# A change to a kernel

A Trainium2 kernel in Tile. Each change is traced through the code before it is run; then its result is given, and at the end why.

## The inputs

From the reference program:

~~~python
D_MODEL = 1024
BATCH = 1
SEQ = 1024
DEPTH = 1
DEC_BATCH = 8
DEC_SEQ = 1
PAST_LEN = 8192
PAGE_SIZE = 128
RMS_EPS = 1e-6
SC_DIM = D_MODEL
SC_WIDTH = 3
SSM_D_INNER = 2 * D_MODEL
SSM_HEAD_DIM = 64
SSM_HEADS = SSM_D_INNER // SSM_HEAD_DIM
SSM_STATE = 128
SSM_GROUPS = 4
SSM_CONV = 4
SSM_CHUNK = 128
SSM_CONV_DIM = SSM_D_INNER + 2 * SSM_GROUPS * SSM_STATE
MEM_LEN = 256
ATTN_HEADS = 4
ATTN_HEAD_DIM = D_MODEL // ATTN_HEADS
ATTN_DIM = ATTN_HEADS * ATTN_HEAD_DIM
N_BRANCHES = 3
FFN_HIDDEN = ((8 * D_MODEL // 3 + 255) // 256) * 256
IN_SIZES = (SC_DIM, SC_DIM, SC_DIM, SSM_D_INNER, SSM_CONV_DIM, SSM_HEADS, ATTN_DIM, N_BRANCHES * D_MODEL)
IN_COLS = sum(IN_SIZES)
kernel_name = 'hybrid_gated_conv_ssd_memattn_step'
~~~

The reference program's inputs, by name, type and shape:

~~~text
x_prompt: float32 [1, 1024, 1024]
x_sample: float32 [8, 1, 1024]
mem_prompt: float32 [1, 256, 1024]
cache_mem_k: float32 [1, 8, 256, 4, 256]
cache_mem_v: float32 [1, 8, 256, 4, 256]
state_conv: float32 [1, 8, 2, 1024]
state_ssm_conv: float32 [1, 8, 3, 3072]
state_ssm: float32 [1, 8, 32, 64, 128]
norm_mix_w: float32 [1, 1024]
w_in: float32 [1, 1024, 12320]
sc_conv_w: float32 [1, 3, 1024]
w_sc_out: float32 [1, 1024, 1024]
ssm_conv_w: float32 [1, 4, 3072]
ssm_conv_b: float32 [1, 3072]
ssm_dt_bias: float32 [1, 32]
ssm_a_log: float32 [1, 32]
ssm_d: float32 [1, 32]
ssm_norm_w: float32 [1, 2048]
w_ssm_out: float32 [1, 2048, 1024]
norm_mem_w: float32 [1, 1024]
w_mem_k: float32 [1, 1024, 1024]
w_mem_v: float32 [1, 1024, 1024]
w_attn_o: float32 [1, 1024, 1024]
w_merge_o: float32 [1, 1024, 1024]
norm_ffn_w: float32 [1, 1024]
w_ffn_gate: float32 [1, 1024, 2816]
w_ffn_up: float32 [1, 1024, 2816]
w_ffn_down: float32 [1, 2816, 1024]
norm_final_w: float32 [1024]
~~~

## The kernel

This version passes the check below. Parts that the changes do not touch are left out, as marked.

~~~python
from collections import deque
from contextlib import ExitStack, nullcontext
import concourse.bass as bass
import concourse.tile as tile
from concourse import mybir
from concourse.masks import make_identity
from concourse._compat import with_exitstack
F32 = mybir.dt.float32
F32R = mybir.dt.float32r
AF = mybir.ActivationFunctionType
ALU = mybir.AluOpType
AX = mybir.AxisListType
PSUM = bass.MemoryType.PSUM
DRAM = bass.MemoryType.DRAM
P = 128
D = 1024
T = 1024
NS = 8
TT = T + NS
# ... lines 20 to 23 left out
KD = D // P
# ... lines 25 to 34 left out
C_SCB, C_SCC, C_SCX, C_Z, C_XBC, C_DT, C_Q, C_G = 0, 1024, 2048, 3072, 5120, 8192, 8224, 9248
@with_exitstack
def tile_kernel(ctx: ExitStack, tc, a, o):
    nc = tc.nc
    V, S, G, PE, SY = nc.vector, nc.scalar, nc.gpsimd, nc.tensor, nc.sync
# ... lines 40 to 59 left out
    def flat(ps):
        return ps[:, :, :CW]
    def t3(t, lo=0):
        return t[:, lo : lo + TT].rearrange("p (n c) -> p n c", n=NCH)
# ... lines 64 to 102 left out
    class Step:
        def __init__(self, src, name, run):
            self.src, self.name, self.run = src, name, run
        def __call__(self):
            self.run()
    def run_next(*queues):
        q = [f for d in queues for f in d]
        (queues[0] or queues[-1]).popleft()
        if len(q) > 1 and isinstance(q[1], Step):
# ... lines 112 to 122 left out
    def ev_tile(name, shape=(P, TT + 4), dt=F32):
        return ev.tile(list(shape), dt, tag="ev", name=name)
# ... lines 125 to 130 left out
    pend = deque()
    def tick():
        if pend:
            f = pend.popleft()
            if f is not None:
                f()
    def flush():
        while pend:
            tick()
    pace = [3, 0.0]
    seam, owed = [], []
    def gemm(w, acts, name, width=P, off=0):
        hi, lo = w
        ps = mm_ps(name)
        nk = len(acts)
        n = int(pace[0] + pace[1])
        pace[1] += pace[0] - n
# ... lines 148 to 164 left out
    def wblock(w, col):
        return w[:, col : col + P].rearrange("(k p) c -> p k c", p=P)
# ... lines 167 to 174 left out
    def st_raw(src, name):
        raw = wp.tile([P, 1024], F32, tag="raw", name=name)
        in_turn("raw", SY.dma_start(raw.rearrange("p (k c) -> p k c", k=KD), src))
# ... lines 178 to 227 left out
    def strassen(src1, src2, forms, nm, sums, outs, early=None, after_t3=None, ready=None, hook=None):
# ... lines 229 to 235 left out
        o11, o12, o21, o22 = outs()
# ... lines 237 to 288 left out
    xT_d = dram("xT_d", [KD, P, TT])
# ... lines 290 to 292 left out
    gt_d = dram("gt_d", [24, P, TT])
    mg_d = dram("mg_d", [KD, P, TT])
    yr_d = dram("yr_d", [KD, P, TT])
    yg_d = dram("yg_d", [KD, P, TT])
# ... lines 297 to 299 left out
    x2_d = dram("x2_d", [KD, P, TT])
# ... lines 301 to 313 left out
    w_in = a["w_in"][0]
# ... lines 315 to 320 left out
    xn = [(act_tile("ah", f"xnh{k}"), act_tile("al", f"xnl{k}")) for k in range(KD)]
    xw = [act_tile(("ah", "al")[k % 2], f"xw{k}", F32) for k in range(KD)]
    ps_dt, ps_b0 = mm_ps("ps_dt"), mm_ps("ps_B0")
    with tc.tile_pool(name="p0", bufs=1) as p0:
# ... lines 325 to 355 left out
        ps = sm_ps("ps_prm")
# ... lines 357 to 361 left out
        w_dt = weights(wblock(w_in, C_DT), "wdt")
        w_b0 = weights(wblock(w_in, C_XBC + 16 * P), "wB0")
# ... lines 364 to 401 left out
        def first_products(g3, k):
# ... lines 403 to 405 left out
            for ps, (wh, wl) in ((ps_dt, w_dt), (ps_b0, w_b0)):
                PE.matmul(ps[:, g3, :CW], wh[:, ks], ah[:, cw], start=(k == 0), stop=False)
                PE.matmul(ps[:, g3, :CW], wh[:, ks], al[:, cw], start=False, stop=False)
                PE.matmul(ps[:, g3, :CW], wl[:, ks], ah[:, cw], start=False, stop=(k == KD - 1))
# ... lines 410 to 412 left out
        for g3 in range(3):
            c, n_all = span(g3)
            for k in range(KD):
# ... lines 416 to 425 left out
        for k in range(KD):
# ... lines 427 to 456 left out
    V.tensor_scalar(t3(dtr), flat(ps_dt)[:HEADS], bias, None, op0=ALU.add)
# ... lines 458 to 465 left out
        ps = sm_ps("ps_dtT")
# ... lines 467 to 491 left out
        ps = sm_ps("ps_ac")
# ... lines 493 to 515 left out
            hs = slice(g * HPG, (g + 1) * HPG)
            for d, t in ((ac_d, act_), (ea_d, eat_)):
                SY.dma_start(d[g].rearrange("c h p -> h c p"), t[hs].rearrange("h (c p) -> h c p", p=P))
    def dt_sample():
        esm = pd_.tile([NS, HEADS], F32, tag="esm", name="esm")
        S.activation(esm, da[:NS, 8, :], AF.Exp)
        exp2 = pd_.tile([16, 2], F32, tag="exp2", name="exp2")
        SY.dma_start(exp2, a["ssm_d"].rearrange("l (t two) -> (l t) two", two=2))
        ex = pd_.tile([16, 2, 64], F32, tag="ex", name="ex")
        V.tensor_copy(ex, bc(exp2.unsqueeze(2), [16, 2, 64]))
        ps = sm_ps("ps_ex")
        for i in range(4):
            exs = pd_.tile([NS, 1024], F32, tag="wide", bufs=2, name=f"exs{i}")
            val = dtT[:NS, 8, :] if i < 2 else esm
            hv = val[:, (i % 2) * 16 : (i % 2) * 16 + 16]
            V.tensor_copy(exs.rearrange("b (h r) -> b h r", r=64), bc(hv.unsqueeze(2), [NS, 16, 64]))
            for j in range(8):
                PE.transpose(
                    ps[:, (i * 8 + j) * NS : (i * 8 + j + 1) * NS], exs[:, j * P : (j + 1) * P], ident[:NS, :NS]
                )
        PE.transpose(ps[:, 256:272], ex.rearrange("t a b -> t (a b)"), ident[:16, :16])
        V.tensor_copy(dts.rearrange("p t b -> p (t b)"), ps[:, :128])
        V.tensor_copy(es.rearrange("p t b -> p (t b)"), ps[:, 128:256])
        V.tensor_copy(dpar, ps[:, 256:272])
    def proj(col, name):
        return gemm(weights(wblock(w_in, col), "w" + name), xn, "ps_" + name)
    def conv(acc, u, hist, key, ct, nt, taps, bias):
        w = [par(key, j * nt + ct) for j in range(taps)]
        hv = hist[:, ct, :].rearrange("p (b j) -> p b j", j=taps - 1)
        ap_s = acc[:, T:TT]
        if bias is None:
            S.activation(acc[:, :T], u[:, 0:T], AF.Copy, scale=w[0])
            V.tensor_scalar(ap_s, hv[:, :, 0], w[0], None, op0=ALU.mult)
        else:
            S.activation(acc[:, :T], u[:, 0:T], AF.Identity, scale=w[0], bias=bias)
            V.tensor_scalar(ap_s, hv[:, :, 0], w[0], bias, op0=ALU.mult, op1=ALU.add)
        for j in range(1, taps - 1):
            V.scalar_tensor_tensor(acc[:, :T], u[:, j : j + T], w[j], acc[:, :T], op0=ALU.mult, op1=ALU.add)
            V.scalar_tensor_tensor(ap_s, hv[:, :, j], w[j], ap_s, op0=ALU.mult, op1=ALU.add)
        j = taps - 1
        V.scalar_tensor_tensor(acc[:, :TT], u[:, j : j + TT], w[j], acc[:, :TT], op0=ALU.mult, op1=ALU.add)
    def sc_pairs(ct):
        accs = []
        for i in (ct, ct + 1):
            o = []
            def outs(i=i, o=o):
                o.extend([pa_["u"](f"c{i}"), pa_["u"](f"su{i}")])
                u = o[1][:, 2 : 2 + TT]
                return o[0][:, HS[0]], o[0][:, HS[1]], None, u[:, HS[1]]
            pa = strassen(
                wblock(w_in, C_SCC + i * P), wblock(w_in, C_SCX + i * P), xforms, f"C{i}", pa_["s"], outs
            )
            c, u = o
            G.memset(u[:, 0:2], 0.0)
            ux = u[:, 2 : 2 + TT]
            V.scalar_tensor_tensor(h3(ux[:, HS[0]]), pa, -1.0, h3(c[:, HS[0]]), op0=ALU.mult, op1=ALU.mult)
            V.tensor_mul(ux[:, HS[1]], ux[:, HS[1]], c[:, HS[1]])
            G.tensor_copy(tail_sc[:, 0, :, i], u[:, T : T + 10])
            acc = ev_tile(f"sacc{i}")
            conv(acc, u, h_sc, "scw", i, 8, 3, None)
            accs.append(acc)
        o = []
        pend.extend([steps.popleft() for _ in range(2)])
        def outs():
            o.extend([pa_["u"](f"b{ct}"), pa_["u"](f"b{ct + 1}")])
            return o[0][:, HS[0]], o[0][:, HS[1]], None, o[1][:, HS[1]]
        pa = strassen(
            wblock(w_in, C_SCB + ct * P), wblock(w_in, C_SCB + (ct + 1) * P), xforms, f"B{ct}", pa_["s"], outs
        )
        a1, a2 = (t[:, :TT] for t in accs)
        V.tensor_mul(a1, a1, o[0][:, :TT])
        SY.dma_start(sc_d[ct], a1)
        V.scalar_tensor_tensor(h3(a2[:, HS[0]]), pa, -1.0, h3(a2[:, HS[0]]), op0=ALU.mult, op1=ALU.mult)
        V.tensor_mul(a2[:, HS[1]], a2[:, HS[1]], o[1][:, HS[1]])
        SY.dma_start(sc_d[ct + 1], a2)
    def q_step(i):
        def s():
            ps = proj(C_Q + i * P, f"q{i}")
            t = ev_tile(f"q{i}")
            S.copy(t3(t), flat(ps))
# ... lines 596 to 608 stand in the diff
        acc = ev_tile("a" + name)
        conv(acc, u, h_xc, "xcw", ct, 24, 4, par("scb", ct))
        S.activation(acc[:, :TT], acc[:, :TT], AF.Silu)
        if ct < 16:
            G.tensor_tensor(dts[:, ct, :], acc[:, T:TT], dts[:, ct, :], op=ALU.mult)
        else:
            G.tensor_copy(bcs[:, ct % 4, :, ct // 20], acc[:, T:TT])
        S.dma_start(xs_d[ct], acc[:, :TT])
    def xbc_tile(ct, name, ps=None, w=None):
        if ps is None:
            ps = gemm(w, xn, "ps_" + name)
        u = ev_tile("u" + name)
        S.copy(t3(u, 3), flat(ps))
        xbc_conv(ct, u, name)
    def xbc_pair(c1, c2, after_t3=None):
        us = []
        def outs():
            us.extend([pa_["u"](f"u{c1}"), pa_["u"](f"u{c2}")])
            return us[0][:, 3 : 3 + HT], us[0][:, 3 + HT : 3 + TT], None, us[1][:, 3 + HT : 3 + TT]
        pa = strassen(
            wblock(w_in, C_XBC + c1 * P), wblock(w_in, C_XBC + c2 * P), xforms, f"X{c1}", pa_["s"], outs,
            after_t3=after_t3,
        )
        xbc_conv(c1, us[0], f"x{c1}")
        S.activation(h3(us[1][:, 3 : 3 + HT]), pa, AF.Copy, scale=-1.0)
        xbc_conv(c2, us[1], f"x{c2}")
    def z_step(i):
        ps = proj(C_Z + i * P, f"z{i}")
        t = ev_tile(f"z{i}")
        S.activation(t3(t), flat(ps), AF.Silu)
        S.dma_start(zs_d[i], t[:, :TT])
    def plain_pair(col, dst, i, nm, func, hook=None, after_t3=None):
        os = []
        def outs():
            os.extend([pa_["u"](f"{nm}{i}"), pa_["u"](f"{nm}{i + 1}")])
            return os[0][:, HS[0]], os[0][:, HS[1]], None, os[1][:, HS[1]]
        pa = strassen(
            wblock(w_in, col + i * P), wblock(w_in, col + (i + 1) * P), xforms, f"{nm}{i}", pa_["s"], outs,
            hook=hook, after_t3=after_t3,
        )
        S.activation(os[0][:, :TT], os[0][:, :TT], func)
        S.dma_start(dst[i], os[0][:, :TT])
        S.activation(os[1][:, HS[1]], os[1][:, HS[1]], func)
        S.activation(h3(os[1][:, HS[0]]), pa, func, scale=-1.0)
        S.dma_start(dst[i + 1], os[1][:, :TT])
    def z_pair(i, hook=None):
        plain_pair(C_Z, zs_d, i, "Z", AF.Silu, hook)
    def gate_pair(i, after_t3=None):
        plain_pair(C_G, gt_d, i, "G", AF.Sigmoid, None, after_t3)
    ssd = ExitStack()
    pool = {}
    def b3(t, n):
        return t.rearrange("p (a b) -> p a b", a=n)
    def sp_tile(shape, tag, name, bufs=2, at="ssd"):
        return pool[at].tile(shape, F32, tag=tag, bufs=bufs, name=name)
    def bc_rows():
        ps = sm_ps("psbc")
        PE.transpose(ps[: 8 * NS, :P], bcs.rearrange("p g b w -> p (g b w)"), ident)
        t = ev_tile("bcr", (8 * NS, P))
        S.copy(t, ps[: 8 * NS, :P])
        SY.dma_start(bc_d.rearrange("g b w p -> (g b w) p"), t)
    def s_rows(t, g, b):
        h = t[0, b, g * HPG : (g + 1) * HPG]
        return h.rearrange("h p n -> (h p) n").rearrange("(t q) n -> q t n", q=P)
    samp = {}
    def s_load(p):
        g, b = divmod(2 * p, NS)
        if p % 2 == 0:
            samp["r"] = ev_tile(f"sr{p}")
            rows_ = bc_d[g, b : b + 4].rearrange("b w p -> (b w p)")
            SY.dma_start(samp["r"][:, :1024], rows_.unsqueeze(0).to_broadcast([P, 1024]))
        samp[p] = act_tile(("ah", "al")[p % 2], f"st{p}", F32), samp["r"]
        for i in range(2):
            SY.dma_start(b3(samp[p][0][:, 512 * i : 512 * i + 512], 4), s_rows(a["state_ssm"], g, b + i))
    def s_step(n):
        g, b = divmod(n, NS)
        t, r = samp[n // 2]
        st = b3(t[:, 512 * (n % 2) : 512 * (n % 2) + 512], 4)
        rb, rc = (r[:, 256 * (n % 4) + P * w : 256 * (n % 4) + P * w + P] for w in range(2))
        for i in range(4):
# ... lines 689 to 715 left out
    def with_steps(n, pair):
        assert not pend
        pend.extend([steps.popleft() for _ in range(n)])
        pair()
        assert not pend
    def ssd_pieces(g, xg, bcg, hold):
# ... lines 722 to 785 left out
            py = sm_ps("py" + nm)
# ... lines 787 to 796 left out
        def third(c):
# ... lines 798 to 804 left out
            else:
                s_new = state["next"]
                ins = V.tensor_tensor(s_new, pss, s_new, op=ALU.add)
# ... lines 808 to 920 left out
    pend.extend([None, dt_softplus, dt_sums, dt_rows, dt_sample])
# ... lines 922 to 962 left out
    w_c0 = weights(wblock(w_in, C_XBC + 20 * P), "wC0")
# ... lines 964 to 974 left out
    memT = [
        (pm.tile([P, KD, P], F32R, tag=f"mh{m}", name=f"memh{m}"), pm.tile([P, KD, P], F32R, tag=f"ml{m}", name=f"meml{m}"))
        for m in range(2)
    ]
    mem_sb = []
    def mem_load():
        for m in range(2):
            t = ev_tile(f"mem{m}", (P, D))
            SY.dma_start(t, a["mem_prompt"][0, m * P : (m + 1) * P, :])
            mem_sb.append(t)
    def mem_rms():
        for m in range(2):
            junk = memT[m][0].rearrange("p k c -> p (k c)")
            S.activation(junk, mem_sb[m], AF.Square, accum_out=mst[:, m : m + 1])
        rsqrt(pm, mrs, mst, D, [P, 2], "m")
        for m in range(2):
            V.tensor_scalar(mem_sb[m], mem_sb[m], mrs[:, m : m + 1], None, op0=ALU.mult)
    def mem_t(m, half):
        hi, lo = memT[m]
        ps = sm_ps(f"ps_mt{m}{half}")
        for k4 in range(4):
            k = half * 4 + k4
            PE.transpose(ps[:, k4 * P : (k4 + 1) * P], mem_sb[m][:, k * P : (k + 1) * P], ident)
        for k4 in range(4):
            k = half * 4 + k4
            pk = ps[:, k4 * P : (k4 + 1) * P]
            S.activation(hi[:, k, :], pk, AF.Copy, scale=par("mem", k))
            V.scalar_tensor_tensor(
                lo[:, k, :], pk, par("mem", k), f32(hi)[:, k, :], op0=ALU.mult, op1=ALU.subtract
            )
    pss_kv = []
    def kv_block(j, q):
        wname, oname, scr = (("w_mem_k", "mk", k_d), ("w_mem_v", "mv", v_d))[j // 4]
        c = slice((j % 4) * 256, (j % 4 + 1) * 256)
        if q == 0:
            pss_kv[:] = [sm_ps(f"ps_kv{j}{m}") for m in range(2)]
        wh, wl = weights(
            a[wname][0, q * 512 : (q + 1) * 512, c].rearrange("(k p) c -> p k c", p=P), f"wkv{j}{q}"
        )
        for k4 in range(4):
            k = q * 4 + k4
            ks = slice(k4 * 256, (k4 + 1) * 256)
            for m, (mh, ml) in enumerate(memT):
                pm_ = pss_kv[m][:, :256]
                PE.matmul(pm_, mh[:, k, :], wh[:, ks], start=(k == 0), stop=False)
                PE.matmul(pm_, ml[:, k, :], wh[:, ks], start=False, stop=False)
                PE.matmul(pm_, mh[:, k, :], wl[:, ks], start=False, stop=(k == KD - 1))
        if q == 0:
            return
        t = ev_tile(f"kv{j}", (P, 2, 256))
        for m in range(2):
            S.copy(t[:, m, :], pss_kv[m][:, :256])
        S.dma_start(o[oname][0, 0].rearrange("(m p) h d -> p m (h d)", p=P)[:, :, c], t)
        S.dma_start(scr[:, :, c].rearrange("m p c -> p m c"), t)
    mem_load()
    pend.extend([None, mem_rms, None])
    pend.extend(lambda m=m: [mem_t(m, half) for half in range(2)] for m in range(2))
    pend.extend(lambda j=j, q=q: kv_block(j, q) for j in range(8) for q in range(2))
    z_step(1)
    def plain3():
        for kt in range(4):
            split_to(*xforms["T3"][kt], raw3[kt // 2][:, HS[kt % 2]])
    mm_stack.close()
    mm_stack = ExitStack()
    st_stack = ExitStack()
    pst[0] = st_stack.enter_context(tc.tile_pool(name="pst1", bufs=1, space=PSUM))
    for i in (2, 4, 6, 8, 10, 12):
        z_pair(i, plain3 if i == 2 else None)
    flush()
    mem_stack.close()
    pxa = pa_stack.enter_context(tc.tile_pool(name="pxa", bufs=1, side="right"))
    pa_["u"] = lambda nm: pxa.tile([P, TT + 4], F32, tag="u", bufs=3, name=nm)
    pa_["s"] = lambda nm: pxa.tile([P, 1024], F32, tag="s", name=nm) if nm[-1] == "a" else ev_tile(nm, (P, 1024))
    for i in (17, 18, 19):
        xbc_pair(i, i + 4)
    bc_rows()
    s_slots()
    for i in range(4):
        xbc_pair(4 * i, 4 * i + 1)
        with_steps(3 if i else 0, lambda: gate_pair(4 * i))
        xbc_pair(4 * i + 2, 4 * i + 3)
        with_steps(3, lambda: gate_pair(4 * i + 2))
        sc_pairs(2 * i)
# ... lines 1058 to 1063 stand in the diff
    pend.append(lambda: b12s.extend(again(rb)))
    groups = [([], [], {}) for _ in range(GROUPS)]
    def load_group(g):
        xg, bcg, _ = groups[g]
        for i, part in ((16, "ah"), (20, "al")):
            t = act_tile(part, f"bc{i}{g}", F32)
            SY.dma_start(t, xs_d[i + g])
            bcg.append(t)
        for i in range(4):
            t = act_tile(("ah", "al")[i % 2], f"x{g}{i}", F32)
            SY.dma_start(t, xs_d[g * 4 + i])
            xg.append(t)
    def plain():
        loaded["wq0"] = load_raw(wblock(w_in, C_Q), "wq0")
# ... lines 1078 to 1084 stand in the diff
    pmm[0] = mm_stack.enter_context(tc.tile_pool(name="pmm1", bufs=2, space=PSUM))
    for name in ("ssr", "ssd", "ssy"):
        pool[name] = ssd.enter_context(tc.tile_pool(name=name, bufs=2, side="right"))
# ... lines 1088 to 1095 stand in the diff
        t = ev_tile(f"in0{k}")
        SY.dma_start(t[:, :TT], src[k])
        ahead.append(t)
    def out_in(src):
        acts[:] = split
        split.clear()
        for k in range(len(acts), KD):
            if not ahead:
                out_load(src, k)
            acts.append(split_act(ahead.popleft()[:, :TT], f"b0{k}"))
    def out_ahead(src):
        for k in range(2):
            out_load(src, k)
        def between(k):
            if k > 1:
                split.append(split_act(ahead.popleft()[:, :TT], f"b0{k - 2}"))
                out_load(src, k)
        seam.append(between)
    def out_part(i, m, w, src, nxt):
        nm = f"{i}{m}"
        if m == 0:
            out_in(src)
        if i != 1:
            gt = ev_tile(f"gt{nm}")
            SY.dma_start(gt[:, :TT], gt_d[(0, 8, 8)[i] + m])
        if i == 2:
            t = ev_tile(f"yr{nm}")
            SY.dma_start(t[:, :TT], yr_d[m])
        if m == KD - 1:
            out_ahead(nxt)
        ps = gemm(weights(wblock(w, m * P), f"wo{nm}"), acts, f"po{nm}")
        if i == 0:
            V.tensor_mul(t3(gt), flat(ps), t3(gt))
            owed.append(lambda: SY.dma_start(mg_d[m], gt[:, :TT]))
        elif i == 1:
            t = ev_tile(f"yr{nm}")
            S.copy(t3(t), flat(ps))
            S.dma_start(yr_d[m], t[:, :TT])
        else:
            V.tensor_tensor(t3(t), flat(ps), t3(t), op=ALU.add)
            V.tensor_mul(t[:, :TT], t[:, :TT], gt[:, :TT])
            owed.append(lambda: SY.dma_start(yg_d[m], t[:, :TT]))
    split = []
    outs = deque()
    ins = ((sc_d, a["w_sc_out"][0]), (yb_d, a["w_ssm_out"][0, 0:D]), (yb_d[8:16], a["w_ssm_out"][0, D : 2 * D]), (at_d, None))
    for i, (src, w) in enumerate(ins[:3]):
        outs.extend(
            Step(
                wblock(w, m * P), f"wo{i}{m}",
                lambda i=i, m=m, w=w, src=src, nxt=ins[i + 1][0]: out_part(i, m, w, src, nxt),
            )
            for m in range(KD)
        )
    for g in range(GROUPS):
        xg, bcg, hold = groups[g]
        pieces = ssd_pieces(g, xg, bcg, hold)
        if g > 0:
            pend.extend([lambda g=g: load_group(g), None])
        pend.extend(pieces[:-3])
# ... lines 1155 to 1161 stand in the diff
        run_next(fillers, outs)
    assert not fillers
    q_rows()
    flush()
    ssd.close()
    ph1.close()
    def conv_state(tl, q, w, op_, os_, pads):
        n = w * 8
        t = ev_tile(f"cs{w}_{q}", (n, P))
        ps = sm_ps(f"pcs{w}_{q}")
        PE.transpose(ps[:n, :P], tl[:, q].rearrange("p j i -> p (j i)"), ident)
        S.copy(t, ps[:n, :P])
        c = slice(q * 8 * P, (q + 1) * 8 * P)
        S.dma_start(op_[:, c].rearrange("j (i c) -> j i c", c=P), t[: pads * 8, :])
        S.dma_start(os_[:, c].rearrange("b (i c) -> b i c", c=P), t[pads * 8 :, :])
    states = [lambda: conv_state(tail_sc, 0, 10, o["p_conv"][0, 0], o["s_conv"][0, :, 1, :], 2)]
    for q in range(3):
        states.append(lambda q=q: conv_state(tail_xc, q, 11, o["p_xconv"][0, 0], o["s_xconv"][0, :, 2, :], 3))
    att_stack = ExitStack()
    at = att_stack.enter_context(tc.tile_pool(name="att", bufs=2))
    if True:
        kTh = at.tile([P, KD, MEM], F32R, tag="kTh", bufs=1, name="kTh")
        kTl = at.tile([P, KD, MEM], F32R, tag="kTl", bufs=1, name="kTl")
        vh = at.tile([P, 2, D], F32R, tag="vh", bufs=1, name="vh")
        vl = at.tile([P, 2, D], F32R, tag="vl", bufs=1, name="vl")
        o_s = at.tile([P, 8, NS], F32, tag="o_s", bufs=1, name="o_s")
        sc_s = at.tile([P, 2, NS, AH], F32, tag="sc_s", bufs=1, name="sc_s")
        pTs = at.tile([P, 2, NS * AH], F32, tag="pTs", bufs=1, name="pTs")
        def kv_in(m):
            vv = ev_tile(f"vv{m}", (P, D))
            SY.dma_start(vv, v_d[m])
            S.copy(vh[:, m, :], vv)
            V.tensor_sub(vl[:, m, :], vv, f32(vh)[:, m, :])
            kk = ev_tile(f"kk{m}", (P, D))
            SY.dma_start(kk, k_d[m])
            for half in range(2):
                ps = sm_ps(f"pskT{m}{half}")
                for i in range(4):
                    k = half * 4 + i
                    PE.transpose(ps[:, i * P : (i + 1) * P], kk[:, k * P : (k + 1) * P], ident)
                kh = kTh[:, half * 4 : half * 4 + 4, m * P : (m + 1) * P]
                S.copy(kh, b3(ps, 4))
                V.tensor_sub(kTl[:, half * 4 : half * 4 + 4, m * P : (m + 1) * P], b3(ps, 4), kh.bitcast(F32))
        qbs = {}
        kcs = {}
        def s_query(b):
            qbs[b] = at.tile([P, D], F32, tag="qb", bufs=1, name=f"qb{b}")
            SY.dma_start(qbs[b], qs_d[b : b + 1, :].to_broadcast([P, D]))
        def s_keys(b, m):
            kcs[b, m] = at.tile([P, D], F32, tag="kc", name=f"kc{b}{m}")
            SY.dma_start(kcs[b, m], a["cache_mem_k"][0, b, m * P : (m + 1) * P].rearrange("m h d -> m (h d)"))
        def s_scores(b, m):
            kc = kcs.pop((b, m))
            for h in range(AH):
                c = slice(h * 256, (h + 1) * 256)
                with tc.issue_after(slot[0]):
                    V.scalar_tensor_tensor(
                        kc[:, c], kc[:, c], 1.0, qbs[b][:, c], op0=ALU.mult, op1=ALU.mult,
                        accum_out=sc_s[:, m, b, h : h + 1],
                    )
        def softmax(pr, src, n, npart, name):
            mxs = at.tile([P, 4], F32, tag="mx", name="mx" + name)
            mx, sm = mxs[:, :2], mxs[:, 2:]
            sv = b3(src, n)
            V.tensor_reduce(mx[:npart, :n], sv, axis=AX.X, op=ALU.max)
            ins = V.tensor_scalar(mx[:npart, :n], mx[:npart, :n], -1.0 / 16.0, None, op0=ALU.mult)
            for i in range(n):
                S.activation(
                    pr[:, i, :], sv[:, i, :], AF.Exp, scale=1.0 / 16.0, bias=mx[:npart, i : i + 1],
                    accum_out=sm[:npart, i : i + 1],
                )
            V.reciprocal(sm[:npart, :n], sm[:npart, :n])
            for i in range(n):
                V.tensor_scalar(pr[:, i, :], pr[:, i, :], sm[:npart, i : i + 1], None, op0=ALU.mult)
            return ins.ins
        s_hold = {}
        def s_softmax():
            ps = sm_ps("pss_sc")
            for m in range(2):
                PE.transpose(
# ... lines 1242 to 1276 left out
            for i in range(8):
                PE.transpose(ps[:, i * NS : (i + 1) * NS], t[:, i * P : (i + 1) * P], ident[:NS, :NS])
            V.tensor_copy(o_s.rearrange("p t b -> p (t b)"), ps[:, :64])
            SY.dma_start(at_d[:, :, T:TT].rearrange("t p b -> p t b"), o_s)
        heads = {}
        slot = [None]
        def a_load(h):
            qt = []
            for i in range(2):
                t = ev_tile(f"qT{h}{i}")
                SY.dma_start(t[:, :TT], q_d[2 * h + i])
                qt.append(split_act(t[:, :TT], f"q{h}{i}"))
            heads[h] = [qt, [], {}]
        def a_scores(h, l2):
            qt = heads[h][0]
            nm = f"{h}_{l2}"
            ps = sm_ps("psa" + nm)
            for i in range(2):
                ls = slice((l2 * 2 + i) * P, (l2 * 2 + i + 1) * P)
                po = ps[:, i * MEM : (i + 1) * MEM]
                for dk in range(2):
                    qh, ql = qt[dk]
                    kh, kl = kTh[:, 2 * h + dk, :], kTl[:, 2 * h + dk, :]
                    PE.matmul(po, qh[:, ls], kh, start=(dk == 0), stop=False)
                    PE.matmul(po, qh[:, ls], kl, start=False, stop=False)
                    PE.matmul(po, ql[:, ls], kh, start=False, stop=(dk == 1))
            pr = at.tile([P, 2, MEM], F32, tag="pr", bufs=3, name="pr" + nm)
            heads[h][2][l2] = pr
            slot[0] = softmax(pr, ps, 2, P, nm)
        def a_probs(h, l2):
            if l2 == 0:
                heads[h][1] = [(act_tile("ah", f"pTh{h}{m}"), act_tile("al", f"pTl{h}{m}")) for m in range(2)]
            pr = heads[h][2].pop(l2)
            ps = sm_ps(f"psp{h}_{l2}")
            for m in range(2):
                for i in range(2):
                    PE.transpose(
                        ps[:, (m * 2 + i) * P : (m * 2 + i + 1) * P], pr[:, i, m * P : (m + 1) * P], ident
                    )
            c = slice(l2 * 256, (l2 + 1) * 256)
            for m in range(2):
                ph, pl = heads[h][1][m]
                pv = ps[:, m * 256 : (m + 1) * 256]
                S.copy(ph[:, c], pv)
                V.tensor_sub(pl[:, c], pv, f32(ph)[:, c])
        def a_out(h, dk):
            ot = ev_tile(f"ot{h}{dk}")
            ds = slice(h * 256 + dk * P, h * 256 + (dk + 1) * P)
            for n in range(2):
                c = slice(n * 512, (n + 1) * 512)
                ps = sm_ps(f"psv{h}{dk}{n}")
                for m in range(2):
                    ph, pl = heads[h][1][m]
                    PE.matmul(ps, vh[:, m, ds], ph[:, c], start=(m == 0), stop=False)
                    PE.matmul(ps, vh[:, m, ds], pl[:, c], start=False, stop=False)
                    PE.matmul(ps, vl[:, m, ds], ph[:, c], start=False, stop=(m == 1))
                S.copy(ot[:, c], ps)
            S.dma_start(at_d[2 * h + dk, :, :T], ot[:, :T])
        pieces = [[(kv_in, 0)], [(kv_in, 1), (a_load, 0)], [], []]
        for h in range(AH):
            for l2 in range(LAG + 4):
                late = [(a_probs, h, l2 - LAG)] if l2 >= LAG else []
                pieces.append(late + ([(a_scores, h, l2)] if l2 < 4 else []))
            if h + 1 < AH:
                pieces.append([(a_load, h + 1)])
            pieces.append([(a_out, h, 0)])
            pieces.append([(a_out, h, 1)])
        for b in range(NS):
            at_ = 3 + 5 * b
            for i, fs in enumerate(
                ([(s_query, b), (s_keys, b, 0)], [(s_keys, b, 1)], [], [(s_scores, b, 0)], [(s_scores, b, 1)])
            ):
                pieces[at_ + i].extend(fs)
        def run(fs):
            for f, *args in fs:
                f(*args)
        pieces = [lambda fs=fs: run(fs) for fs in pieces]
        pieces += [s_softmax, lambda: s_values(0), s_probs, None]
        for b in range(NS):
            pieces += [lambda b=b: s_out(b), None]
        pend.extend(pieces)
        pend.extend(states)
        pend.extend([None, s_back])
        pace[0] = 5
        while pend:
            run_next(outs)
        pace[0] = 3
        att_stack.close()
        ph2 = ctx.enter_context(tc.tile_pool(name="ph2", bufs=1))
        assert not pend
        outs.append(Step(wblock(a["w_attn_o"][0], 0), "wo30", None))
        while len(outs) > 1:
            run_next(outs)
    def big(name):
        return ph2.tile([P, TT], F32, tag="big", bufs=8, name=name)
    merged = []
    out_in(at_d)
    for m in range(KD):
        w = weights(wblock(a["w_attn_o"][0], m * P), f"wo3{m}")
        if m + 1 < KD:
            loaded[f"wo3{m + 1}"] = load_raw(wblock(a["w_attn_o"][0], (m + 1) * P), f"wo3{m + 1}")
        merged.append(big(f"mg{m}"))
        SY.dma_start(merged[m], mg_d[m])
        yg = ev_tile(f"yg{m}")
        SY.dma_start(yg[:, :TT], yg_d[m])
        gt = ev_tile(f"gt3{m}")
        SY.dma_start(gt[:, :TT], gt_d[16 + m])
        ps = gemm(w, acts, f"po3{m}")
        V.tensor_add(merged[m], merged[m], yg[:, :TT])
        V.tensor_mul(t3(gt), flat(ps), t3(gt))
        V.tensor_add(merged[m], merged[m], gt[:, :TT])
    aux_stack = ExitStack()
    auxp = aux_stack.enter_context(tc.tile_pool(name="aux", bufs=3))
    def aux(name):
        return auxp.tile([P, TT], F32, tag="aux", name=name)
    mg = [split_act(merged[m], f"mgs{m}") for m in range(KD)]
    x2 = [None] * KD
    rfs = [None, None]
    def norm_half(half, sq):
        rfs[half] = ev_tile(f"rf{half}")
        t = rfs[half]
        starts = [n * HC + c for n in range(2) for c in (0, P, HC - P)]
        ps = sm_ps(f"psf{half}")
        for i, c in enumerate(starts):
            PE.matmul(ps[:, i : i + 1], sq[:, c : c + P], ones[:, 0:1], start=True, stop=True)
        r, v = t[:, 600:606], t[:, 606:612]
        s_ = t[:, 612:618]
        V.tensor_scalar(v, ps[:, :6], 1.0 / D, EPS, op0=ALU.mult, op1=ALU.add)
        S.activation(s_, v, AF.Sqrt)
        V.reciprocal(r, s_)
        V.tensor_mul(s_, r, r)
        V.scalar_tensor_tensor(s_, v, -0.5, s_, op0=ALU.mult, op1=ALU.mult)
        V.scalar_tensor_tensor(r, s_, 1.5, r, op0=ALU.add, op1=ALU.mult)
        for n in range(2):
            ps = sm_ps(f"psr{half}{n}")
            for i in range(3):
                c = starts[i]
                PE.transpose(ps[:, c : c + P], bc(r[:, 3 * n + i : 3 * n + i + 1], [P, P]), ident)
            S.copy(t[:, n * HC : (n + 1) * HC], ps[:, :HC])
    def normed(m, half):
        t = x2[m][:, HS[half]]
        V.scalar_tensor_tensor(t, t, par("ffn", m), rfs[half][:, :HT], op0=ALU.mult, op1=ALU.mult)
        return t
    forms = {}
    fx = {}
    def form(f, kt, src):
        if kt % 2 == 0:
            mk = fx.get(f) or (lambda part, nm: act_tile(part, nm, shape=(P, 2, HT)))
            pair = (mk("ah", f"{f}{kt}h"), mk("al", f"{f}{kt}l"))
            forms.setdefault(f, []).extend(tuple(t[:, i, :] for t in pair) for i in range(2))
        split_to(*forms[f][kt], src)
    def form_first(kt):
        form("B11", kt, normed(kt, 0))
    def form_second(kt):
        form("B21", kt, normed(kt + 4, 0))
    for half in range(2):
        sq = ev_tile(f"sq{half}")
        for m in range(KD):
            xt = aux(f"xT{half}{m}")
            SY.dma_start(xt[:, :HT], xT_d[m][:, HS[half]])
            wh, wl = weights(wblock(a["w_merge_o"][0], m * P), f"wm{half}{m}")
            ps = mm_ps(f"pm{half}{m}")
            for k, (ah, al) in enumerate(mg):
                if k in (0, 3, 6):
                    tick()
                ks = slice(k * P, (k + 1) * P)
                for i, (wt, x) in enumerate(((wh, ah), (wh, al), (wl, ah))):
                    for n in range(2):
                        PE.matmul(
                            ps[:, n, :HC], wt[:, ks], x[:, half * HT + n * HC : half * HT + (n + 1) * HC],
                            start=(k == 0 and i == 0), stop=(k == KD - 1 and i == 2),
# ... lines 1448 to 1458 left out
        if half == 0:
            pend.extend([None, None] + [lambda sq=sq: norm_half(0, sq)] + [None])
            for kt in range(4):
                pend.extend([lambda kt=kt: form_first(kt), None, lambda kt=kt: form_second(kt), None])
# ... lines 1463 to 1474 left out
    for i, (nm, j) in enumerate((("g", 0), ("u", 0), ("g", 2), ("u", 2), ("g", 4), ("u", 4))):
# ... lines 1476 to 1481 left out
        blocks.append(
            (wblock(ffn[nm], j * P), f"{nm}{j}", lambda nm=nm, j=j: ev_tile(f"{nm}{j}e")[:, :TT], keep)
# ... lines 1484 to 1490 left out
    g0 = st_sums(wblock(ffn["g"], 0), wblock(ffn["g"], P), "g0", ev_sums)
# ... lines 1492 to 1506 left out
    def hidden_pair(nm, j):
        o = []
        e = early.get((nm, j))
        def outs():
# ... lines 1511 to 1519 left out
        pa = strassen(
            wblock(src, j * P), wblock(src, (j + 1) * P), forms, f"{nm}{j}",
            ev_sums, outs, e, ready=g0 if (nm, j) == ("g", 0) else None,
# ... lines 1523 to 1553 left out
    def down(js, hs):
        nk = len(js)
        for m in range(KD):
# ... lines 1557 to 1568 left out
            V.tensor_tensor(t3(x2[m]), flat(ps), t3(x2[m]), op=ALU.add)
    hs[0], hs[1], hs[2] = hidden(0), hidden(1), hidden(2)
    for m in range(KD):
# ... lines 1572 to 1611 left out
    ):
        w = c1 - c0
        for m0 in range(0, KD, 3):
            ms = range(m0, min(m0 + 3, KD))
# ... lines 1616 to 1627 left out
_INS = [
    "x_prompt", "x_sample", "mem_prompt", "cache_mem_k", "cache_mem_v", "state_conv", "state_ssm_conv", "state_ssm",
    "norm_mix_w", "w_in", "sc_conv_w", "w_sc_out", "ssm_conv_w", "ssm_conv_b", "ssm_dt_bias", "ssm_a_log", "ssm_d",
# ... lines 1631 to 1638 left out
def kernel(**inputs):
# ... lines 1640 to 1645 left out
    arrays, ins, outs = {}, {}, {}
    for name in _INS:
        x = _np.ascontiguousarray(inputs[name])
        arrays[f"in_{name}_dram"] = x
        ins[name] = nc.dram_tensor(f"in_{name}_dram", x.shape, _mybir.dt.from_np(x.dtype), kind="ExternalInput").ap()
    for name, shape in _OUTS:
        outs[name] = nc.dram_tensor(f"out_{name}_dram", shape, F32, kind="ExternalOutput").ap()
    with _tile.TileContext(nc) as tc:
        tile_kernel(tc, ins, outs)
    r = _run(nc, [arrays], core_ids=[0])
    return tuple(r.results[0][f"out_{name}_dram"] for name, _ in _OUTS)
~~~

## The check

Each version is built for the chip and then run in the instruction-level simulator with its race detector on. The run must end, and the outputs must be finite and agree with the reference within bounds. A version can fail by a data race, a semaphore race, a deadlock, NaN or inf, wrong values, a read of memory that it has not written, or a refusal by the build. The simulator fills memory that was never written with NaN and refuses most reads of bytes that still belong to an earlier tile. Tile gives a tile its slot at its first write; tiles of one tag take their slots in the order in which the code first writes them, while other ready work may be reordered; a deadlock over slots is found when the kernel is built.

## Change 1, to the kernel above

~~~diff
--- before.py
+++ after.py
@@ -596,13 +596,6 @@
             G.tensor_copy(qs[:, i, :], t[:, T:TT])
             S.dma_start(q_d[i], t[:, :TT])
         return [Step(wblock(w_in, C_Q + i * P), f"wq{i}", s)]
-    def gate_step(i):
-        def s():
-            ps = proj(C_G + i * P, f"g{i}")
-            t = ev_tile(f"g{i}")
-            S.activation(t3(t), flat(ps), AF.Sigmoid)
-            S.dma_start(gt_d[i], t[:, :TT])
-        return [Step(wblock(w_in, C_G + i * P), f"wg{i}", s)]
     def xbc_conv(ct, u, name):
         G.memset(u[:, 0:3], 0.0)
         G.tensor_copy(tail_xc[:, ct // 8, :, ct % 8], u[:, T : T + 11])
@@ -1058,6 +1051,8 @@
     with_steps(3, lambda: z_pair(14))
     with_steps(2, lambda: gate_pair(16))
     assert not steps
+    gate_pair(18)
+    gate_pair(20)
     rb = ev_tile("rb")
     SY.dma_start(rb[:, :TT], r_d.to_broadcast([P, TT]))
     b12s = []
@@ -1078,7 +1073,7 @@
         load_group(0)
         for kt in range(4):
             split_to(*xforms["T3"][kt], b12s[kt // 2][:, HS[kt % 2]])
-    gate_pair(18, plain)
+    gate_pair(22, plain)
     st_stack.close()
     pa_stack.close()
     ch_stack.close()
@@ -1088,8 +1083,6 @@
     fillers = deque()
     for i in range(8):
         fillers.extend(q_step(i))
-    for i in range(20, 24):
-        fillers.extend(gate_step(i))
     acts = []
     ahead = deque()
     def out_load(src, k):
@@ -1155,7 +1148,7 @@
         pend.append(lambda g=g, hold=hold: [z_load(g, t, hold) for t in range(2)])
         pend.extend(pieces[-3:])
         pend.extend(z_pieces(g, xg, hold) + [None] + group_norm(g, xg, hold))
-    pace[0] = len(pend) / (len(fillers) + KD)
+    pace[0] = len(pend) / (len(fillers) + KD + 2)
     while fillers or pend:
         if len(fillers) == 1:
             out_ahead(sc_d)
~~~

### Trace

1. Hunks in order.
 - Hunk 1 removes `gate_step`, the plain projection that wrote `gt_d[i]` from a `gemm`.
 - Hunk 2 adds `gate_pair(18)` and `gate_pair(20)` before `rb`. They touch the `u`, `s` and `ev` tags and `gt_d[18..21]`.
 - Hunk 3 turns `gate_pair(18, plain)` into `gate_pair(22, plain)`, writing `gt_d[22..23]`.
 - Hunk 4 drops four gate fillers, so `fillers` holds 8 q steps where it held 12 steps.
 - Hunk 5 changes the divisor of `pace[0]` from 12 + 8 = 20 to 8 + 8 + 2 = 18.

2. Hunk 1: does a printed line still call `gate_step`? The only printed caller was the loop that hunk 4 deletes. Left-out lines cannot be checked.

3. Hunks 2 and 3: is every gate row still written? Pairs 18, 20 and 22 write rows 18 to 23. Pairs 0 to 14 come from the `range(4)` loop and pair 16 from `with_steps(2, ...)`. All 24 rows are covered. The last consumer reads `gt_d[16 + m]`, rows 16 to 23, much later.

4. Is `plain` still applied to T3 at the right time? It overwrites `xforms["T3"]` from `b12s`, which the queued `b12s.extend(again(rb))` fills. That lambda is appended after pairs 18 and 20 and before pair 22. So 18 and 20 use the intact T3, and pair 22 replaces it through `after_t3`, as pair 18 did. `pend` is empty on entry to pairs 18 and 20, because `with_steps` ends on `assert not pend`; `tick` accepts an empty queue through `if pend:`. Each pair takes two `u` tiles out of three, the same per-pair demand as pair 16. No operand of a new kind appears.

5. Hunk 4: what does the loop see with 8 fillers? At `len(fillers) == 1` the remaining step is q7, and `out_ahead(sc_d)` runs there. Every `sc_d` row was written by `sc_pairs` earlier, so that read is covered. `loaded["wq0"]` still matches the first filler.

6. Hunk 5: how many `outs` steps does the SSD loop consume? Let L be `len(pend)`. Each `gemm` takes `n = int(pace[0] + pace[1])` ticks, with the fraction carried. Before, 20 gemms were needed: 12 fillers and 8 outs, leaving 24 - 8 = 16. Now 17 gemms tick at most floor(17L/18), below L, so an 18th is needed: 8 fillers and at least 10 outs. At most 14 outs remain. The tick placement inside `gemm` (lines 148 to 164) is left out; this count takes the printed `n` as the number of ticks. A rounding shortfall would only consume one more.

7. Does moving outs 8 and 9 (`i = 1`, m = 0 and 1) into the SSD loop read `yb_d` too early? `out_part(0, 7)` calls `out_ahead(yb_d)` at gemm 16, after 15/18 of L. Rows 0 to 7 belong to groups 0 and 1, if group g writes rows 4g to 4g+3, as `xs_d[g * 4 + i]` suggests; the writing lines in `group_norm` are left out. Each group's pieces end with `group_norm` before the next group's, so two of four groups are about half of L. On that layout no early read arises here. `yb_d[8:16]` is loaded at out 15, after the loop and its `flush()`.

8. What does the attention loop now do with 14 outs? Its lines are `pace[0] = 5`, `while pend: run_next(outs)`. The length of `pieces` follows from the printed code: 4 + 4(LAG + 4 + 2) + 3 = 31 + 4·LAG. The indexing `pieces[at_ + i]` reaches 3 + 5·7 + 4 = 42, so at least 43 entries exist and LAG is at least 3. Then come `s_softmax`, `s_values(0)`, `s_probs`, None (4), then 8·2 = 16 for `s_out`, 4 `states`, and `[None, s_back]`. The total is at least 43 + 4 + 16 + 4 + 2 = 69.

9. The carry `pace[1]` is below one and 5 is an integer, so each gemm ticks 5. Old schedule at 69: 14 gemms, 16 outs available, so outs 22 and 23 ran after the loop in `while len(outs) > 1`. New schedule: gemm 1 is out 10 (`i = 1`, m = 2), gemm 6 is out 15, gemm 13 is out 22, gemm 14 is out 23. After 13 gemms 65 items have been ticked. `s_back`, item 69 or later, has not run.

10. What does out 23 do before its gemm? It is `out_part(2, 7)`, with `nxt = ins[3][0] = at_d`. The line `if m == KD - 1: out_ahead(nxt)` precedes `ps = gemm(...)`. `out_ahead` calls `out_load(src, 0)` and `out_load(src, 1)`, each `SY.dma_start(t[:, :TT], src[k])`. So `at_d[0]` and `at_d[1]` are read over all 1032 columns before any tick of gemm 14.

11. Who has written those bytes? `a_out` writes `at_d[2 * h + dk, :, :T]`, columns 0 to 1023 only. Columns 1024 to 1031 come from `SY.dma_start(at_d[:, :, T:TT]...)`, after the transposes that fill `o_s`. The header of that function is left out, but it needs every sample's result and is the tail of the sample chain; the queue's only item fitting it is `s_back`, the last. The eight columns of tiles 0 and 1 are therefore read before any write. Could Tile's ordering rescue the read? Tile orders accesses by the traced sequence, so a later write becomes a write after the read, not before it. Hence no race, but unwritten memory.

12. Do those values reach an output? `between` splits `b00` and `b01` from the loaded tiles, `out_in(at_d)` takes `split` into `acts`, and the `w_attn_o` gemms consume them for the sample tokens. NaN would spread into `merged` and the later outputs. Should LAG exceed 3, or rounding consume an eleventh out, `run_next(outs)` would meet an empty deque at `popleft()` while `pend` still holds items, which would end the build with an error.

13. Weighing: the gate pairs and the T3 timing hold. The pacing does not. It uses two more outs in the SSD phase and leaves attention with none to spare, so the prefetch of `at_d` moves ahead of `s_back`. On the printed counts this is met on every schedule. The likeliest first report is a read of never-written DRAM in `at_d[0][:, 1024:1032]`; NaN downstream is the same fault seen later, and an empty deque at build is the alternative if the left-out counts are larger. The forecast is a failure by reading unwritten memory.

Verdict before the run: it reads memory that it has not written, or goes out of bounds (chance of passing: 14 in 100).

### Result

The version produced NaN or inf.

~~~text
NonfiniteError: at_d_90 has 1024 nan elements, 0.7751937984496124%
~~~

## Trying a fix

Steps 9 to 11 found it: out 23 prefetches `at_d` before `s_back`. The message's 1024 NaNs are 128 partitions by eight sample columns, 0.775% of one 128 by 1032 tile. Holding the last out until `pend` is empty supplies the order, keeping the new divisor.

~~~diff
--- before.py
+++ after.py
@@ -1353,5 +1353,8 @@
         pace[0] = 5
         while pend:
-            run_next(outs)
+            if len(outs) > 1:
+                run_next(outs)
+            else:
+                tick()
         pace[0] = 3
         att_stack.close()
~~~

Thirteen outs give 65 ticks; bare ticks then drain the last items, `s_back` included, and out 23 runs in the closing loop after `at_d` is complete. The empty deque is excluded too. The new risk is that a store still in `owed` keeps its `ev` tile while the bare pieces take others; only about four items remain, so a deadlock is unlikely. A fault hidden behind the NaN remains possible. Chance of passing: 87 in 100.

The patched version passed the check.

The pass bears out that holding the last Step until `s_back` has run is enough; the patched version was not run on a chip. The patch cures the fault and keeps all five hunks. On the printed counts two `states`, a None and `s_back` run without a gemm around them. The 65 ticks rest on left-out lines 148 to 164. The carry in `pace[1]` is untouched, and the new guard tolerates a rounding shortfall in the SSD loop.

## Why change 1 failed

Tile's dependencies follow traced order, so a write traced later cannot feed a read traced earlier. In the passing kernel nothing but the count protected these lines: 16 outs remained on entry to attention, 14 gemms ticked up to 70 items, and outs 22 and 23 ran after the loop. A chip would be harmed: it would use whatever stale bytes DRAM holds for the eight sample columns (not run).

The trace in hindsight. The forecast was right about the cause, but its verdict named a read of unwritten memory or an access out of bounds, while the check reported NaN, found in `at_d` itself. Steps 8 to 11 decided it and hold. Step 13 named the place rightly, `at_d`, but expected NaN only downstream and later; that part did not hold.

Step 6 guessed that `n` is the number of ticks, and step 11 that `s_back` holds the sample write. The 1024 NaN, eight columns of one slab, support the second guess, and so does the pass once the last out waits for the queue to drain.

The result also closes step 12's alternative. The program was built, so `popleft()` met no empty deque; with 14 outs at 5 ticks, 70 items is the most that fits, which leaves LAG at 3 if `n` is the number of ticks. Step 7's row layout of `yb_d` rested on left-out lines; neither run objects to it. The patched version no longer depends on the exact count, because `run_next(outs)` is called there only while more than one out remains.

To carry over. When a change shifts how many queued gemms one phase consumes, recount the ticks left for the next phase, and check that each prefetch issued before its gemm still follows the last queued writer of every column it loads.
